# A change to a kernel

A Trainium2 kernel in raw Bass. Each change is traced through the code before it is run; then its result is given, and at the end why.

## The inputs

From the reference program:

~~~python
D_MODEL = 1024
BATCH = 1
SEQ = 256
DEPTH = 1
DEC_BATCH = 8
DEC_SEQ = 1
PAST_LEN = 2048
PAGE_SIZE = 128
N_META = 16
RET_HEADS = 4
RET_DK = 128
RET_DV = 256
RET_QK = RET_HEADS * RET_DK
RET_V = RET_HEADS * RET_DV
CHUNK = 128
LEAD_PAD = (-N_META) % CHUNK
ROPE_BASE = 10000.0
POOL_WINDOWS = (2, 4, 8, 16)
POOL_GROUPS = 4
POOL_GROUP_DIM = D_MODEL // 8
POOL_WIDTH = POOL_GROUPS * POOL_GROUP_DIM
POOL_BUF = max(POOL_WINDOWS) - 1
N_EXPERTS = 32
TOP_K = 4
D_FF = D_MODEL
SWIGLU_LIMIT = 7.0
SWIGLU_ALPHA = 1.702
MOE_BLOCK = 128
EPS = 1e-6
IN_WIDTHS = (RET_QK, RET_QK, RET_V, RET_V, POOL_WIDTH, D_MODEL, D_MODEL)
IN_TOTAL = sum(IN_WIDTHS)
IN_SPLITS = tuple(int(s) for s in np.cumsum(IN_WIDTHS)[:-1])
kernel_name = "gated_retention_pool_moe_step"
_drawn_inputs = setup_inputs
def setup_inputs(seed: int = 0) -> dict:
    key = jax.random.key(seed)
    ks = jax.random.split(key, 24)
    f32 = jnp.float32
    nrm = lambda k, shape, s: jax.random.normal(k, shape, f32) * s
    return {
        "x_prompt": nrm(ks[0], (BATCH, SEQ, D_MODEL), 1.0),
        "x_sample": nrm(ks[1], (DEC_BATCH, DEC_SEQ, D_MODEL), 1.0),
        "state_ret": nrm(ks[2], (DEPTH, DEC_BATCH, RET_HEADS, RET_DK, RET_DV), 0.5),
        "state_pool": nrm(ks[3], (DEPTH, DEC_BATCH, POOL_BUF, POOL_WIDTH), 1.0),
        "meta_tokens": nrm(ks[4], (N_META, D_MODEL), 1.0),
        "norm_mix": 1.0 + nrm(ks[5], (DEPTH, D_MODEL), 0.05),
        "w_in": nrm(ks[6], (DEPTH, D_MODEL, IN_TOTAL), D_MODEL ** -0.5),
        "ret_gn": 1.0 + nrm(ks[7], (DEPTH, RET_V), 0.05),
        "pool_w": nrm(ks[8], (DEPTH, POOL_GROUPS, POOL_GROUP_DIM, POOL_GROUP_DIM), POOL_GROUP_DIM ** -0.5),
        "pool_scale": 1.0 + nrm(ks[9], (DEPTH, POOL_WIDTH), 0.05),
        "w_ret_branch": nrm(ks[10], (DEPTH, RET_V, D_MODEL), RET_V ** -0.5),
        "w_pool_branch": nrm(ks[11], (DEPTH, POOL_WIDTH, D_MODEL), POOL_WIDTH ** -0.5),
        "w_out": nrm(ks[12], (DEPTH, D_MODEL, D_MODEL), D_MODEL ** -0.5),
        "norm_ffn": 1.0 + nrm(ks[13], (DEPTH, D_MODEL), 0.05),
        "w_router": nrm(ks[14], (DEPTH, D_MODEL, N_EXPERTS), D_MODEL ** -0.5),
        "b_router": nrm(ks[15], (DEPTH, N_EXPERTS), 0.01),
        "w_gate_up": nrm(ks[16], (DEPTH, N_EXPERTS, D_MODEL, 2 * D_FF), D_MODEL ** -0.5),
        "b_gate_up": nrm(ks[17], (DEPTH, N_EXPERTS, 2 * D_FF), 0.02),
        "w_down": nrm(ks[18], (DEPTH, N_EXPERTS, D_FF, D_MODEL), D_FF ** -0.5),
        "b_down": nrm(ks[19], (DEPTH, N_EXPERTS, D_MODEL), 0.02),
        "norm_final": 1.0 + nrm(ks[20], (D_MODEL,), 0.05),
    }
def setup_inputs(seed=0):
    import zlib
    import numpy as np
    out = dict(_drawn_inputs(seed))
    spreads = {}
    factors = {'b_gate_up': 5.648, 'b_down': 6.54}
    for name, (base, spread) in spreads.items():
        noise = np.random.default_rng([zlib.crc32(name.encode()), seed]).standard_normal(out[name].shape)
        drawn = base * np.exp(spread * noise) if base else spread * noise
        out[name] = __import__('jax').numpy.asarray(drawn.astype(out[name].dtype))
    for name, factor in factors.items():
        out[name] = (out[name] * factor).astype(out[name].dtype)
    return out
~~~

## The kernel

This version passes the check below. Parts that the changes do not touch are left out, as marked.

~~~python
from contextlib import ExitStack
import numpy as np
import concourse.bass as bass
from concourse import mybir
F32 = mybir.dt.float32
F32R = mybir.dt.float32r
I32 = mybir.dt.int32
U32 = mybir.dt.uint32
ALU = mybir.AluOpType
ACT = mybir.ActivationFunctionType
AX = mybir.AxisListType
P = 128
D = 1024
KD = D // P
WARM = 6
NPR, NS, NM = 256, 8, 16
NT = NPR + NS
# ... lines 18 to 22 left out
NE = 32
# ... lines 24 to 28 left out
EPS = 1e-6
# ... lines 30 to 104 left out
AUX_AT = {a: i for i, a in enumerate(AUX)}
# ... lines 106 to 122 left out
for _n, _w in (("ident", 128), ("eps", 4), ("before", 128), ("ones", 128), ("iota", CAP), ("experts", NE), ("passes", 8), ("fold", NE),
# ... lines 124 to 129 left out
def constants():
# ... lines 131 to 157 left out
    put("eps", EPS)
# ... lines 159 to 163 left out
def build(nc, ins, outs):
# ... lines 165 to 167 left out
    with ExitStack() as ctx:
        def sem(name):
            return ctx.enter_context(nc.semaphore(name))
# ... lines 171 to 211 left out
        def const(name):
            o, w = CONST[name]
            return consts[:, o:o + w] if o < N_KEPT else mix_consts[:, o - N_KEPT:o - N_KEPT + w]
        ident, ones = const("ident"), const("ones")
        z_T = sb("z_T", KD * NT).rearrange("p (k t) -> p k t", k=KD)
        y_T = z_T
        normed = sb("normed", 3 * D).rearrange("p (t d) -> p t d", t=3)
# ... lines 219 to 221 left out
        small = sb("small", 136)
        stats = small[:, 0:24].rearrange("p (h s) -> p h s", h=H)
        moments = small[:, 24:32].rearrange("p (h s) -> p h s", h=H)
        spread = small[:, 32:36]
        sumsq, rms, rstd = small[:, 40:44], small[:, 44:47], small[:, 48:51]
        top = small[:, 56:80].rearrange("p (t j) -> p t j", t=3)
        neg_top = small[:, 80:83]
        gate_sum, gate_rec = small[:, 84:87], small[:, 88:91]
        most = small[0:1, 92:93]
        beyond = small[0:1, 96:104]
        passes_f = small[0:1, 104:105]
        y_sums, y_sum = small[:, 112:118], small[:, 118:121]
        ffn_pairs = small[:, 128:136]
# ... lines 235 to 241 left out
        vk = in_late_ring(2 * D + 2 * H * DK + DV + 2 * DK)
# ... lines 243 to 250 left out
        tok = vk[:, 0:3 * D].rearrange("p (t d) -> p t d", t=3)
        v_tok = vk[:, 0:2 * D].rearrange("p (t v) -> p t v", t=2)
        k_tok = vk[:, 2 * D:2 * D + 2 * H * DK].rearrange("p (t d) -> p t d", t=2)
        small_rows = vk[:, 2 * D + 2 * H * DK:]
# ... lines 255 to 261 left out
        rows = rs[:, 0:D]
# ... lines 263 to 280 left out
        last_lo, last_hi = (sb(n, D, F32R, at_end) for n in ("last_lo", "last_hi"))
        at_end.close()
        assert 2 * KD * CAP == D
        act_T = sb("act_T", 2 * KD * CAP).rearrange("p (j k c) -> p j k c", j=2, k=KD)
        h_raw = sb("h_raw", D)[:, :]
# ... lines 286 to 288 left out
        out_hi, out_lo = sb("out_hi", D, F32R), sb("out_lo", D, F32R)
# ... lines 290 to 293 left out
        w_final = slot(FINAL_SLOT)[:, 0:D]
        g_T = sb("g_T", NT)
        g_b = sb("g_b", NT)
        hot_T, hot_last = (sb(n, NT, F32R) for n in ("hot_T", "hot_last"))
        slot_gates = sb("slot_gates", 4)
        slot_gate, slot_gate_last = (slot_gates[:, i:i + 1] for i in range(2))
        out_sq = sb("out_sq", D)[:, :]
# ... lines 301 to 305 left out
        psum = ctx.enter_context(nc.psum_tensor("psum", [P, 8, 512], F32))
# ... lines 307 to 310 left out
        Y_HALVES = [(n, t) for n in range(2) for t in (0, 1, 2)]
        x_in = [sem(f"x_in{t}") for t in range(3)]
        ident_in, consts_in, rows_in, hist_in, misc_in, final_in = (
            sem(n) for n in ("ident_in", "consts_in", "rows_in", "hist_in", "misc_in", "final_in"))
        wmix_in = [sem(f"wmix_in{s}") for s in range(MIX_SLOTS)]
        state_in = [sem(f"state_in{b}") for b in range(NS)]
        state_out = [sem(f"state_out{b}") for b in range(NS)]
        expert_in = [sem(f"expert_in{s}") for s in range(RING)]
        pair_in = [sem(f"pair_in{s}") for s in range(RING - 1)]
        stored, y_out = sem("stored"), sem("y_out")
        cleared, sq_done, rms_done, rstd_ready, rstd_turned = (
            sem(n) for n in ("cleared", "sq_done", "rms_done", "rstd_ready", "rstd_turned"))
        params_turned, params_ready, x_turned, u_ready, kept = (
            sem(n) for n in ("params_turned", "params_ready", "x_turned", "u_ready", "kept"))
        norm_in, norm_turned, norm_ready, few_turned, raw_scaled, few_scaled, first_half_in = (
            sem(n) for n in ("norm_in", "norm_turned", "norm_ready", "few_turned", "raw_scaled", "few_scaled",
                             "first_half_in"))
        tile_done, act_took, dve_took = sem("tile_done"), sem("act_took"), sem("dve_took")
        aux_done, aux_took, roped = sem("aux_done"), sem("aux_took"), sem("roped")
        pooled_ready, k_meta_ready, few_cleared = (sem(n) for n in ("pooled_ready", "k_meta_ready", "few_cleared"))
        v_saved, rank_one_ready, state_ready = (sem(n) for n in ("v_saved", "rank_one_ready", "state_ready"))
        spread_in = [sem(f"spread_in{s}") for s in range(4)]
        outer_read, o_s_ready, ret_out = sem("outer_read"), sem("o_s_ready"), sem("ret_out")
        spread_ready, spread_rooted = sem("spread_ready"), sem("spread_rooted")
        zeroed = sem("zeroed")
        y_squared, y_turned, xn_ready, router_ready, totals_done = (
            sem(n) for n in ("y_squared", "y_turned", "xn_ready", "router_ready", "totals_done"))
        squares_summed = sem("squares_summed")
        parts_done, parts_took = sem("parts_done"), sem("parts_took")
        logits_done, neg_ready, exp_ready, chosen_ready, placed, passes_ready, place_ready = (
            sem(n) for n in ("logits_done", "neg_ready", "exp_ready", "chosen_ready", "placed", "passes_ready",
                             "place_ready"))
        dve_step, act_step, pool_step = sem("dve_step"), sem("act_step"), sem("pool_step")
        used, half_done = sem("used"), sem("half_done")
        one_hot_ready, pair_hot_ready, gated_ready, gathered, x_ready = (
            sem(n) for n in ("one_hot_ready", "pair_hot_ready", "gated_ready", "gathered", "x_ready"))
        raw_ready, hidden_turned, hidden_took, silu_ready, act_ready = (
            sem(n) for n in ("raw_ready", "hidden_turned", "hidden_took", "silu_ready", "act_ready"))
        gate_biased, gate_clipped, up_clipped = sem("gate_biased"), sem("gate_clipped"), sem("up_clipped")
        down_half, out_ready, out_split, hot_ready = (sem(n) for n in ("down_half", "out_ready", "out_split", "hot_ready"))
        gates_turned, g_T_ready, g_b_ready, scattered, y_added = (
            sem(n) for n in ("gates_turned", "g_T_ready", "g_b_ready", "scattered", "y_added"))
        gated_turned = sem("gated_turned")
        y_first_ready = sem("y_first_ready")
        bias_in, last_in = sem("bias_in"), [sem(f"last_in{i}") for i in range(4)]
        later_in = [sem(f"later_in{i}") for i in range(3)]
# ... lines 357 to 364 stand in the diff
            def __call__(self, ins):
                self.n += 1
                ins.then_inc(self.s, 1)
                return ins
            def wait(self):
                self.eng.wait_ge(self.s, self.n + self.base)
        def wait_taken(eng, n):
            if n < T_YB:
                eng.wait_ge(act_took, n + 1)
            else:
                eng.wait_ge(dve_took, n - T_YB + 1)
        TILES = ((0, P), (P, P), (2 * P, NS))
        gu_w = ins["w_gate_up"].rearrange("l e (k p i) f -> (l e) p k (i f)", p=P, i=4)
        dn_w = ins["w_down"].rearrange("l e (k p i) f -> (l e) p k (i f)", p=P, i=4)
        def chunk_number(r, chunks, p, c):
            if chunks is HEAD:
                return PASS * r + c
            return PASS * r + len(BODY) * (p - 1) + len(HEAD) + c
        def wait_chunk(pe, r, p0, it, c):
            kind, s = signal(p0, c)
# ... lines 385 to 389 left out
        def load_chunk(sp, p0, p, c):
# ... lines 391 to 405 left out
            pieces = [0, D, 2 * D, 3 * D, 3 * D + 512, 4 * D] if final else [0, 2 * D, 4 * D]
            for i, (a, b) in enumerate(zip(pieces, pieces[1:])):
# ... lines 408 to 414 left out
        def _(sp):
# ... lines 416 to 486 left out
            def load_final(r):
                sp.wait_ge(used, PASS * r + PASS - RING + 1)
                sp.dma_start(w_final, ins["norm_final"].rearrange("(a d) -> a d", a=1).broadcast_to([P, D])).then_inc(
# ... lines 490 to 506 left out
            sp.wait_ge(y_s_ready, 1)
# ... lines 508 to 514 left out
        def _(pool):
            step = Steps(pool, pool_step)
            nc.gpsimd.memset(small[:, 0:4], 1.0).then_inc(cleared, 1)
            nc.gpsimd.memset(y_sums, 0.0).then_inc(zeroed, 1)
# ... lines 519 to 537 left out
            def rank_one(b):
                pool.wait_ge(spread_in[b % 4], 16 * (b // 4 + 1))
                nc.gpsimd.tensor_tensor(spread_v[:, b % 4], spread_v[:, b % 4],
                                        k_cols[:, :, b:b + 1].broadcast_to([P, H, DV]),
                                        ALU.mult).then_inc(rank_one_ready, 1)
# ... lines 543 to 553 left out
            nc.gpsimd.tensor_scalar(k_meta, k_few, const("meta_dec"), None, ALU.mult).then_inc(k_meta_ready, 1)
            step(nc.gpsimd.tensor_copy(k_cols, k_T[:, :, NPR:NT]))
            step.wait()
# ... lines 557 to 559 left out
            for g, w in enumerate(WINDOWS):
                pool.wait_ge(act_took, P0 + g + 1)
                src, lag = p_ext[:, g], 1
                for i in range(g + 1):
                    dst = win[:, i % 2]
                    step(nc.gpsimd.tensor_tensor(dst[:, 2 * lag - 1:n], src[:, 2 * lag - 1:n],
                                                 src[:, lag - 1:n - lag], ALU.add))
                    step.wait()
                    src, lag = dst, 2 * lag
                step(nc.gpsimd.tensor_scalar(src[:, NM:n], src[:, NM:n], 1.0 / w, None, ALU.mult))
                pool.wait_ge(aux_took, AUX_AT[("hist",)] + 1)
                step(nc.gpsimd.tensor_tensor(hist_sum[:, g], hist_sum[:, g], p_s[:, g], ALU.add))
                step.wait()
                step(nc.gpsimd.tensor_scalar(hist_sum[:, g], hist_sum[:, g], 1.0 / w, None, ALU.mult))
                step(nc.gpsimd.tensor_tensor(pooled[:, g, 0:NPR], src[:, NM:n], p_ext[:, g, NM:n], ALU.subtract))
                step.wait()
# ... lines 576 to 579 left out
            nc.gpsimd.tensor_tensor(w_router, w_router, norm_ffn.rearrange("p (k e) -> p k e", e=1).broadcast_to(
                [P, KD, NE]), ALU.mult).then_inc(router_ready, 1)
# ... lines 582 to 599 left out
        def _(pe):
# ... lines 601 to 682 left out
            def fold_parts():
                pe.wait_ge(parts_took, 1)
                for t in (0, 2, 1):
                    c0, n = TILES[t]
                    mm(psum[0:n, 3, t * NE:(t + 1) * NE], logit_parts[:, c0:c0 + n], const("fold"), start=t == 0, stop=False)
# ... lines 688 to 720 left out
            def turn_roots():
                pe.wait_ge(kept, 5)
                pe.wait_ge(rstd_ready, 1)
                for t, n in enumerate((P, P, few)):
                    last = mm(psum[:, 3, t * P:t * P + n], rstd[0:n, t:t + 1].broadcast_to([n, P]), ident[0:n, 0:n],
# ... lines 726 to 794 left out
            add_squares(squares_last, True).then_inc(squares_summed, 1)
            for t, (c0, n) in enumerate(TILES):
# ... lines 797 to 804 left out
            before = const("before")
# ... lines 806 to 814 left out
            def use_gate_up(r, p0, p, it, c, j, half):
# ... lines 816 to 824 left out
                for i, n in order[2 * half:2 * half + 2]:
                    x = x_last[:, 2 * k + i] if p0 == NPAIR - 1 and j == 1 else x_T[:, 2 * k + i, j]
                    gate, up = (slot(s)[:, i * UNIT + a + n * 512:i * UNIT + a + (n + 1) * 512] for a in (0, D))
# ... lines 828 to 834 left out
            def down_rows(slots, hidden, h, i, n):
                for j in range(2):
                    w = slot(slots[j])[:, i * D + n * 512:i * D + (n + 1) * 512]
# ... lines 838 to 849 left out
                order = [(i, n) for n in range(2) for i in range(4)] if h else [(i, n) for i in range(4)
                                                                              for n in range(2)]
                for i, n in order:
                    last = down_rows(slots, act_T, h, i, n)
                last.then_inc(used, 2)
            def use_last_down(r, c, hidden, piece):
                p = NPAIR - 1
                j, _, k = LAST[c]
                h = k // 2
                if piece == 0:
                    slots = down_there(r, p, 0, c)
                else:
                    slots = [chunk_slot(p, c + x) for x in range(2)]
                    if 2 * j + h < 3:
                        pe.wait_ge(later_in[2 * j + h], 32 * r + 32)
                if j == 1 and h == 0 and piece == 0:
                    for n in range(2):
                        pe.wait_ge(out_split, 2 * NPAIR * r + 2 * p + n)
                        for i in range(2):
                            last = down_rows(slots, hidden, h, i, n)
# ... lines 870 to 875 stand in the diff
                if piece == 1:
                    last.then_inc(used, 2)
            def turn_hidden(r, p, j):
                for m in range(KD):
                    if m % 4 == 0:
                        pe.wait_ge(raw_ready, 2 * NE * r + 4 * p + 2 * j + 1 + m // 4)
                    f0 = m // 4 * 4 * P + m % 4
                    last = pe.transpose(psum[:, 6 + m // 4, (m % 4) * P:(m % 4 + 1) * P],
                                        h_raw[:, f0:f0 - m % 4 + 4 * P:4], ident)
                last.then_inc(hidden_turned, 1)
            def gather(r, g, half, bank):
                if half == 0:
                    pe.wait_ge(one_hot_ready, GATHERS * r + g + 1)
                for k in range(4 * half, 4 * half + 4):
                    for t in range(3):
                        last = mm(psum[:, bank + half, (k % 4) * P:(k % 4 + 1) * P],
                                  normed[:, t, k * P:(k + 1) * P],
                                  one_hot[:, t].rearrange("p j c -> p (j c)"), start=t == 0, stop=t == 2)
                last.then_inc(gathered, 1)
            def turn_gates(r):
                pe.wait_ge(gates_ready, r + 1)
                for t, (c0, n) in enumerate(TILES):
# ... lines 898 to 903 left out
                last.then_inc(gated_turned, 1)
            def scatter(r, s, tiles, bias=False):
                for d in tiles:
                    if d >= 2:
                        pe.wait_ge(y_added, ADDS * r + KD * s + d)
                    o, c = psum[:, 6 + d % 2, 0:NT], slice(d * P, (d + 1) * P)
                    if bias:
                        mm(o, b_dn[0:NE, c], g_b[0:NE, :], start=True, stop=True).then_inc(scattered, 1)
                    else:
                        mm(o, out_hi[:, c], hot_T[:, :], start=True, stop=False)
                        mm(o, out_lo[:, c], hot_T[:, :], start=False, stop=True).then_inc(scattered, 1)
            def turn_y(t):
                c0, n = TILES[t]
                for d in range(KD):
                    mm(y_tok(t)[0:n, d * P:(d + 1) * P], y_T[:, d, c0:c0 + n], ident, start=d % 4 == 0, stop=False,
                       is_transpose=True)
            def top_up(n, t, hot, final):
                c0, rows_n = TILES[t]
                o, c = y_tok(t)[0:rows_n, n * 512:(n + 1) * 512], slice(n * 512, (n + 1) * 512)
                hi, lo = (last_hi, last_lo) if final else (out_hi, out_lo)
# ... lines 924 to 931 stand in the diff
                for d in range(KD):
                    if d >= 2:
                        pe.wait_ge(y_restored, KD * past + d - 1)
                    for t, (c0, n) in enumerate(TILES):
                        last = pe.transpose(psum[:, 4 + d % 2, c0:c0 + n], y_rows[t][0:n, d * P:(d + 1) * P], ident[0:n, 0:n])
                    last.then_inc(y_returned, 1)
            def load_passes():
                pe.wait_ge(passes_ready, 1)
                return pe.value_load(passes_i[0:1, 0:1], min_val=1, max_val=NPASS)
            def one_pass(r, known=None):
                if known is None:
                    pe.wait_ge(xn_ready, 3)
                gather(r, 0, 0, 4)
                if known is None:
                    count_tokens()
                for c in range(KC):
                    for half in range(2):
                        use_gate_up(r, 0, 0, 0, c, 0, half)
                    if c == 1:
                        gather(r, 0, 1, 4)
# ... lines 952 to 996 left out
                scatter(r, BIAS_AT - 1, range(KD), bias=True)
# ... lines 998 to 1034 left out
                for t in range(3):
                    top_up(0, t, hot_T, False)
# ... lines 1037 to 1040 left out
                top_up(1, 0, hot_T, False)
                return passes
            def finish(passes):
                for n, t in Y_HALVES:
                    if t == 0:
                        pe.wait_ge(out_split, 2 * NPAIR * passes + n)
                    top_up_last(n, t).then_inc(y_full, 1)
# ... lines 1048 to 1050 left out
            with pe.Else():
                with pe.Fori(0, NPASS - 1) as past:
                    r = past + 1
                    with pe.If(passes > r):
                        pe.wait_ge(out_split, 2 * NPAIR * r + 1)
                        for n, t in Y_HALVES:
# ... lines 1057 to 1063 left out
        def _(act_e):
            step = Steps(act_e, act_step)
            A = nc.scalar.activation
# ... lines 1067 to 1071 left out
            step(A(small[:, 1:2], small[:, 0:1], ACT.Sqrt))
            act_e.wait_ge(norm_ready, 1)
            for k in range(KD):
                act_e.wait_ge(x_turned, k // 2 * 2 + 2)
                A(x_raw[:, k, 0:NPR], psum[:, 4 + k // 2, (k % 2) * NPR:(k % 2 + 1) * NPR], ACT.Copy,
                  scale=norm_mix[:, k:k + 1]).then_inc(raw_scaled, 1)
            act_e.wait_ge(ident_in, 16)
            act_e.wait_ge(sq_done, 1)
            A(rms, sumsq[:, 0:3], ACT.Sqrt, bias=const("eps")[:, 0:1]).then_inc(rms_done, 1)
            for n in range(T_YB):
# ... lines 1082 to 1095 left out
                elif n < G0:
                    g = n - P0
                    nc.scalar.copy(p_ext[:, g, 0:NM], ps[:, NT:NA])
                    nc.scalar.copy(p_s[:, g], ps[:, NPR:NT])
                    last = nc.scalar.copy(p_ext[:, g, NM:], ps[:, 0:NPR])
                elif n < GA0:
                    last = A(z_T[:, n - G0], ps[:, 0:NT], ACT.Silu)
                elif n < GB0:
                    if n == GA0:
                        act_e.wait_ge(aux_took, AUX_AT[("o", 1)] + 1)
                    last = A(gate_a[:, n - GA0], ps[:, 0:NT], ACT.Sigmoid)
                elif n < N_IN:
                    last = A(gate_b[:, n - GB0], ps[:, 0:NT], ACT.Sigmoid)
                else:
                    g = n - T_POOL
                    last = A(pooled[:, g], ps[:, 0:NT], ACT.Copy, scale=pool_scale[:, g:g + 1])
                last.then_inc(act_took, 1)
                if n in ROOT_AFTER:
                    i = ROOT_AFTER[n]
                    heads = 1 if i == 2 else H
# ... lines 1116 to 1126 stand in the diff
                act_e.wait_ge(y_turned, t + 1)
                A(normed[0:n, t].rearrange("p (k i c) -> p k i c", k=2, i=4),
                  banks((4, 6, 0)[t], 2)[0:n].rearrange("p (k c i) -> p k i c", k=2, i=4), ACT.Copy,
                  scale=rstd[0:n, t:t + 1]).then_inc(xn_ready, 1)
            def exponents():
                act_e.wait_ge(neg_ready, 1)
                for t, (_, n) in enumerate(TILES):
                    A(expd[0:n, t], logits[0:n, t], ACT.Exp, bias=neg_top[0:n, t:t + 1]).then_inc(exp_ready, 1)
                A(sumsq[0:1, 0:1], sumsq[0:1, 0:1], ACT.Silu).then_inc(out_split, 1)
            def take_hidden(r, p, j, last, again=True):
                act_e.wait_ge(half_done, NE * r + 2 * p + j + 1)
                if again:
                    act_e.wait_ge(hidden_turned, NE * r + 2 * p + j)
                nc.scalar.copy(h_raw[:, 0:512], psum[:, 2 * j]).then_inc(raw_ready, 1)
                act_e.wait_ge(used, last + 1)
                nc.scalar.copy(h_raw[:, 512:D], psum[:, 2 * j + 1]).then_inc(raw_ready, 1)
            def silu(r, p, j):
                act_e.wait_ge(gate_clipped, NE * r + 2 * p + j + 1)
                A(hs, hg, ACT.Silu, scale=ALPHA).then_inc(silu_ready, 1)
            def take_gates(r, p, bank, gate):
                act_e.wait_ge(gated_turned, NPAIR * r + p + 1)
                A(g_T[:, :], psum[:, bank, 0:NT], ACT.Copy, accum_out=gate).then_inc(g_T_ready, 1)
            def take_down(r, p, last, gate, hi=out_hi):
                act_e.wait_ge(down_half, NPAIR * r + p + 1)
                act_e.wait_ge(g_T_ready, NPAIR * r + p + 1)
                A(hi[:, 0:512], psum[:, 4], ACT.Copy, scale=gate).then_inc(out_ready, 1)
                act_e.wait_ge(used, last + 1)
                A(hi[:, 512:D], psum[:, 5], ACT.Copy, scale=gate).then_inc(out_ready, 1)
# ... lines 1155 to 1157 left out
            def one_pass(r, known=None):
# ... lines 1159 to 1170 left out
                    take_down(r, p - 1, chunk_number(r, BODY, p, 2 * KC - 1), slot_gate)
                    take_hidden(r, p, 1, chunk_number(r, BODY, p, 3 * KC - 1))
                    silu(r, p, 1)
                p = NPAIR - 1
                take_hidden(r, p, 0, chunk_number(r, LAST, p, KC - 1))
                take_gates(r, p - 1, 4, slot_gate)
                silu(r, p, 0)
                act_e.wait_ge(hot_ready, NPAIR * r + p)
                take_gates(r, p, 5, slot_gate_last)
                take_hidden(r, p, 1, chunk_number(r, LAST, p, 2 * KC - 1))
                silu(r, p, 1)
                passes = load_passes() if known is None else known
                A(small[:, 1:2], small[:, 0:1], ACT.Sqrt)
                take_down(r, p - 1, chunk_number(r, LAST, p, 3 * KC - 1), slot_gate)
                take_down(r, p, chunk_number(r, LAST, p, 4 * KC - 1), slot_gate_last, last_hi)
                return passes
            def finish(passes):
                for i, (n, t) in enumerate(Y_HALVES):
                    rows_n = TILES[t][1]
                    c = slice(n * 512, (n + 1) * 512)
# ... lines 1191 to 1198 stand in the diff
                act_e.wait_ge(y_ready, 1)
                act_e.dma_start(y_prompt[0, P:2 * P, :], normed[:, 1, :]).then_inc(y_out, 16)
            passes = one_pass(0)
            with act_e.If(passes < 2):
                finish(1)
            with act_e.Else():
                with act_e.Fori(0, NPASS - 1) as past:
                    r = past + 1
                    with act_e.If(passes > r):
                        act_e.wait_ge(y_whole, r)
                        for t, (_, n) in enumerate(TILES):
                            nc.scalar.copy(y_rows[t][0:n], y_tok(t)[0:n]).then_inc(y_kept, 1)
                        one_pass(r, passes)
                finish(passes)
        @block.vector
        def _(dve):
            V = nc.vector
            step = Steps(dve, dve_step)
            def aux(a):
                i = AUX_AT[a]
# ... lines 1219 to 1221 left out
                if kind == "v":
                    c = slice(a[1] * P, (a[1] + 1) * P)
                    V.tensor_tensor(v_tok[:, :, c], ps[:, 0:2 * P].rearrange("p (t c) -> p t c", t=2),
                                    rstd[:, 0:2].rearrange("p (t c) -> p t c", c=1).broadcast_to([P, 2, P]), ALU.mult)
                    h, v = a[1] // 2, a[1] % 2
                    last = V.tensor_scalar(v_few[32 * h:32 * h + NS + NM, v * P:(v + 1) * P],
                                           ps[0:NS + NM, 2 * P:3 * P], rstd[0:NS + NM, 2:3], None, ALU.mult)
                elif kind == "k":
                    j = a[1]
                    c = slice(j * P, (j + 1) * P)
                    V.tensor_scalar(k_tok[:, :, c], ps[:, 0:2 * P].rearrange("p (t c) -> p t c", t=2),
                                    const("k_dec")[:, j:j + 1], None, ALU.mult)
# ... lines 1234 to 1239 left out
                elif kind == "hist":
                    for g, w in enumerate(WINDOWS):
                        rows_g = ps[:, g * P:g * P + NS * PBUF].rearrange("p (b t) -> p b t", b=NS)
                        last = V.tensor_reduce(hist_sum[:, g], rows_g[:, :, PBUF - w + 1:], AX.X, ALU.add)
                elif kind == "s_meta":
                    last = V.tensor_copy(ret_s[:, 0], psum[:, bank:bank + H, 0:DV])
                elif kind == "score":
                    c = a[1]
                    V.tensor_tensor(qd[:, c], q_T[:, :, c * P:(c + 1) * P],
                                    const("q_dec").rearrange("p (h i) -> p h i", h=H), ALU.mult)
                    last = V.tensor_tensor(scores[:, c].rearrange("p h i -> p (h i)"), ps, const("mask"), ALU.mult)
                elif kind == "s_next":
                    c = a[1]
                    for h in range(H):
                        last = V.scalar_tensor_tensor(ret_s[:, 1 - c, h], ret_s[:, c, h], CHUNK_DEC[h],
                                                      banks(bank, 2)[:, h * DV:(h + 1) * DV], ALU.mult, ALU.add)
# ... lines 1256 to 1260 left out
                elif kind == "z_s":
                    dve.wait_ge(act_took, GA0)
                    z_s = z_T[:, :, NPR:NT].rearrange("p (h v) b -> p h v b", v=2)
                    step(V.tensor_tensor(z_s, z_s, ps[:, 0:2 * P].rearrange("p (v h c) -> p h v c", v=2, h=H)[
                        :, :, :, 0:NS], ALU.mult))
                    step.wait()
                    last = V.tensor_tensor(z_T[:, :, NPR:NT], z_T[:, :, NPR:NT], gn_w.rearrange(
                        "p (k b) -> p k b", b=1).broadcast_to([P, KD, NS]), ALU.mult)
                elif kind == "z":
                    j = a[1]
                    last = V.scalar_tensor_tensor(z_T[:, j, 0:NPR], ps[:, 0:NPR], gn_w[:, j:j + 1], z_T[:, j, 0:NPR],
                                                  ALU.mult, ALU.mult)
                last.then_inc(aux_took, 1)
            def next_state(b):
                dve.wait_ge(state_in[b], 16)
                dve.wait_ge(rank_one_ready, b + 1)
                for h in range(H):
                    last = V.scalar_tensor_tensor(state_s(b)[:, h], state_s(b)[:, h], STEP_DEC[h],
                                                  spread_v[:, b % 4, h], ALU.mult, ALU.add)
                last.then_inc(state_ready, 1)
            def group_norm(i, ps, heads):
                for h in range(heads):
                    step(V.bn_stats(stats[:, h], ps[:, h * DV:(h + 1) * DV]))
                step.wait()
# ... lines 1285 to 1288 left out
                step(V.reciprocal(spread[:, 0:heads], spread[:, 0:heads]))
                step.wait()
                for h in range(heads):
                    last = V.tensor_scalar(normed[:, i, h * DV:(h + 1) * DV], ps[:, h * DV:(h + 1) * DV],
                                           moments[:, h, 0:1], spread[:, h:h + 1], ALU.subtract, ALU.mult)
# ... lines 1294 to 1304 left out
            V.tensor_tensor(x_raw[:, :, NPR:NA], psum[:, 3, 0:KD * few].rearrange("p (k c) -> p k c", k=KD),
                            norm_mix.rearrange("p (k c) -> p k c", c=1).broadcast_to([P, KD, few]),
                            ALU.mult).then_inc(few_scaled, 1)
            for n in range(2):
                step(V.bn_stats(row_stats[:, 2, n], tok[:, 2, n * 512:(n + 1) * 512]))
            step.wait()
            for t in range(3):
                step(V.bn_aggr(row_moments[:, t], row_stats[:, t].rearrange("p n s -> p (n s)")))
            step.wait()
            step(V.tensor_tensor(sumsq[:, 0:3], row_moments[:, :, 0], row_moments[:, :, 0], ALU.mult))
            step.wait()
            V.tensor_tensor(sumsq[:, 0:3], sumsq[:, 0:3], row_moments[:, :, 1], ALU.add).then_inc(sq_done, 1)
# ... lines 1317 to 1322 left out
            dve.wait_ge(rms_done, 1)
            V.reciprocal(rstd, rms).then_inc(rstd_ready, 1)
# ... lines 1325 to 1327 left out
            for k in range(KD):
# ... lines 1329 to 1331 left out
                V.tensor_tensor(u_T[:, k], x_raw[:, k], psum[:, 3, 0:NA], ALU.mult).then_inc(u_ready, 1)
            dve.wait_ge(rstd_ready, 1)
            for n in range(T_OUT):
                if K0 <= n < P0:
# ... lines 1336 to 1342 left out
                    step(V.scalar_tensor_tensor(x, x, s, const("cos")[:, 0:w], ALU.mult, ALU.mult))
                    step(V.scalar_tensor_tensor(y, y, s, const("sin")[:, 0:w], ALU.mult, ALU.mult))
                    step.wait()
                    if j < H:
                        V.tensor_tensor(k_T[:, j], x, y, ALU.add).then_inc(roped, 1)
                    else:
# ... lines 1349 to 1352 left out
                        step(V.tensor_tensor(own, x[:, NPR:NT], y[:, NPR:NT], ALU.add))
                        V.tensor_tensor(q_T[:, h], x[:, 0:NT], y[:, 0:NT], ALU.add).then_inc(roped, 1)
                        if h == H - 1:
                            dve.wait_ge(roped, 8)
                elif T_YB <= n < T_YA:
# ... lines 1358 to 1360 left out
                    V.tensor_tensor(gate_b[:, d], psum[:, n % 3, 0:NT], gate_b[:, d], ALU.mult).then_inc(dve_took, 1)
                elif T_YA <= n:
# ... lines 1363 to 1366 left out
                    step(V.tensor_tensor(gate_a[:, d], psum[:, n % 3, 0:NT], gate_a[:, d], ALU.mult))
                    step.wait()
                    V.tensor_tensor(gate_a[:, d], gate_a[:, d], gate_b[:, d], ALU.add).then_inc(dve_took, 1)
                for a in AUX_AFTER[n]:
                    aux(a)
                if 24 <= n < 24 + NS:
                    next_state(n - 24)
                if n == 33:
                    dve.wait_ge(outer_read, NS)
                    group_norm(2, psum[:, 3, 0:DV], 1).then_inc(o_s_ready, 1)
            for n in range(T_OUT, T_END):
                d = n - T_OUT
                dve.wait_ge(tile_done, n + 1)
                if d == 0:
                    dve.wait_ge(zeroed, 6)
                V.tensor_tensor(y_T[:, d], psum[:, n % 3, 0:NT], x_kept[:, d, 0:NT], ALU.add).then_inc(dve_took, 1)
                dve.wait_ge(dve_took, n - T_YB + 1)
                if 0 < d < KD - 1:
                    step(V.tensor_tensor(squares_last[:, 0:NT], y_T[:, d], y_T[:, d], ALU.mult))
                    step.wait()
                    V.tensor_tensor(squares_sum[:, 0:NT], squares_sum[:, 0:NT], squares_last[:, 0:NT], ALU.add).then_inc(y_squared, 1)
# ... lines 1388 to 1395 stand in the diff
                step(V.scalar_tensor_tensor(logits[0:n, t], psum[0:n, 3, t * NE:(t + 1) * NE], rstd[0:n, t:t + 1],
                                            b_router[0:n, :], ALU.mult, ALU.add))
            step.wait()
            for t, (_, n) in enumerate(TILES):
                step(V.max(top[0:n, t], logits[0:n, t]))
            step.wait()
            for t, (_, n) in enumerate(TILES):
                step(V.max_index(top_i[0:n, t], top[0:n, t], logits[0:n, t]))
            step.wait()
            step(V.tensor_copy(top_f[:, :, :], top_i[:, :, :]))
            step.wait()
            step(V.tensor_tensor(match,
                                 const("experts").rearrange("p (t j e) -> p t j e", t=1, j=1).broadcast_to(
                                     [P, 3, TOPK, NE]),
                                 top_f[:, :, 0:TOPK].rearrange("p t (j e) -> p t j e", e=1).broadcast_to(
                                     [P, 3, TOPK, NE]), ALU.is_equal))
            step.wait()
            V.tensor_reduce(chosen[:, :, :], match.rearrange("p t j e -> p t e j"), AX.X, ALU.add).then_inc(
                chosen_ready, 1)
            dve.wait_ge(chosen_ready, 1)
            step(V.tensor_scalar(place[:, :, 1:NE + 1], chosen[:, :, :], -FAR, FAR, ALU.mult, ALU.add))
            step.wait()
            dve.wait_ge(placed, 1)
            step(V.tensor_tensor(place[:, :, 1:NE + 1], place[:, :, 1:NE + 1],
                                 psum[:, 2, 0:3 * NE].rearrange("p (t e) -> p t e", t=3), ALU.add))
            step.wait()
            iota = const("iota").rearrange("p (t j c) -> p t j c", t=1, j=1).broadcast_to([P, 3, 2, CAP])
# ... lines 1423 to 1427 left out
            def take_one_x(half, bank, j, to):
                k = slice(4 * half, 4 * half + 4)
                return V.tensor_tensor(to[:, k], psum[:, bank + half].rearrange("p (k j c) -> p k j c", k=4, j=2)[:, :, j],
                                       ffn_pairs[:, k].rearrange("p (k c) -> p k c", c=1).broadcast_to([P, 4, CAP]),
                                       ALU.mult)
# ... lines 1433 to 1443 left out
            for t, (_, n) in enumerate(TILES):
                last = V.tensor_scalar(neg_top[0:n, t:t + 1], top[0:n, t, 0:1], -1.0, None, ALU.mult)
# ... lines 1446 to 1450 left out
            step.wait()
            step(V.tensor_scalar(beyond, const("passes")[0:1], most, None, ALU.is_lt))
            step.wait()
            step(V.tensor_reduce(passes_f, beyond, AX.X, ALU.add))
            step.wait()
# ... lines 1456 to 1458 left out
            step(V.tensor_tensor(gates[:, :, :], expd[:, :, :], chosen[:, :, :], ALU.mult))
            step.wait()
            step(V.tensor_reduce(gate_sum, gates[:, :, :], AX.X, ALU.add))
            step.wait()
            step(V.tensor_scalar(gate_sum, gate_sum, 1e-30, None, ALU.max))
            step.wait()
            step(V.reciprocal(gate_rec, gate_sum))
            step.wait()
            V.tensor_tensor(gates[:, :, :], gates[:, :, :],
                            gate_rec.rearrange("p (t a) -> p t a", a=1).broadcast_to([P, 3, NE]),
                            ALU.mult).then_inc(gates_ready, 1)
            dve.wait_ge(gates_ready, 1)
            V.tensor_scalar(gates_s[:, :, :], gates[:, :, :], 1.0 / ALPHA, None, ALU.mult).then_inc(y_added, 1)
            dve.wait_ge(y_added, 1)
            take_first_x(0, 1)
            def bias(e, m0):
# ... lines 1475 to 1479 left out
            def take_down(r, p, gate, hi=out_hi, lo=out_lo):
                for n in range(2):
                    c = slice(n * 512, (n + 1) * 512)
                    dve.wait_ge(out_ready, 2 * NPAIR * r + 2 * p + 1 + n)
                    V.scalar_tensor_tensor(lo[:, c], psum[:, 4 + n], gate, hi[:, c].bitcast(F32), ALU.mult,
# ... lines 1485 to 1488 left out
            def gate_pair(r, p):
                same_place(pair_hot, 2 * p + 1).then_inc(pair_hot_ready, 1)
                dve.wait_ge(pair_hot_ready, NPAIR * r + p + 1)
                V.tensor_tensor(gated, pair_hot, gates_s[:, :, bass.ds(2 * p, 2)].rearrange(
                    "p t (j c) -> p t j c", c=1).broadcast_to([P, 3, 2, CAP]), ALU.mult).then_inc(gated_ready, 1)
            def before_silu(r, p, j):
# ... lines 1495 to 1497 left out
                V.tensor_tensor(hg, turned[:, :, 0], bias(e, 0), ALU.add).then_inc(gate_biased, 1)
                V.tensor_tensor(hu, turned[:, :, 1], bias(e, KD), ALU.add).then_inc(hidden_took, 1)
# ... lines 1500 to 1503 left out
            def after_silu(r, p, j, hidden):
# ... lines 1505 to 1507 left out
                V.scalar_tensor_tensor(hidden[:, j], hu, 1.0, hs, ALU.add, ALU.mult).then_inc(act_ready, 1)
            def add_scattered(r, n, tiles=range(KD)):
                for d in tiles:
                    dve.wait_ge(scattered, ADDS * r + KD * n + d + 1)
                    V.tensor_tensor(y_T[:, d], y_T[:, d], psum[:, 6 + d % 2, 0:NT], ALU.add).then_inc(y_added, 1)
# ... lines 1513 to 1515 left out
            def one_pass(r, known=None):
# ... lines 1517 to 1524 left out
                def body(p, added, last=False):
# ... lines 1526 to 1537 left out
                    take_hot(r, p - 1, hot_T)
# ... lines 1539 to 1543 left out
                with dve.Fori(1, BIAS_AT) as p:
                    body(p, 0)
                add_scattered(r, BIAS_AT - 1)
                with dve.Fori(BIAS_AT, NPAIR - 2) as p:
                    body(p, 1)
                body(NPAIR - 2, 1, True)
                p = NPAIR - 1
                before_silu(r, p - 1, 1)
                after_silu(r, p - 1, 1, act_T)
                gate_pair(r, p - 1)
                before_silu(r, p, 0)
                after_silu(r, p, 0, act_last)
                take_hot(r, p - 1, hot_T)
                dve.wait_ge(gated_turned, NPAIR * r + p)
                gate_pair(r, p)
                take_hot(r, p, hot_last)
                before_silu(r, p, 1)
                after_silu(r, p, 1, act_last)
                take_down(r, p - 1, slot_gate)
                take_down(r, p, slot_gate_last, last_hi, last_lo)
                return load_passes() if known is None else known
            def finish(passes):
                dve.wait_ge(final_in, 16 * passes)
                for i, (n, t) in enumerate(Y_HALVES):
                    c = slice(n * 512, (n + 1) * 512)
# ... lines 1569 to 1579 stand in the diff
                V.tensor_scalar(normed[0:NS, 2], normed[0:NS, 2], rstd[0:NS, 2:3], None, ALU.mult).then_inc(y_s_ready, 1)
            passes = one_pass(0)
            with dve.If(passes < 2):
                finish(1)
            with dve.Else():
                with dve.Fori(0, NPASS - 1) as past:
                    r = past + 1
                    with dve.If(passes > r):
                        V.tensor_scalar(place[:, :, :], place[:, :, :], float(CAP), None, ALU.subtract).then_inc(
                            place_ready, 1)
                        dve.wait_ge(place_ready, r)
                        dve.wait_ge(y_whole, r)
                        choose_first()
                        for d in range(KD):
                            dve.wait_ge(y_returned, KD * past + d + 1)
                            V.tensor_copy(y_T[:, d], psum[:, 4 + d % 2, 0:NT]).then_inc(y_restored, 1)
                        for half in range(2):
                            take_first_x(r, half)
                        one_pass(r, passes)
                finish(passes)
_INS = ["x_prompt", "x_sample", "state_ret", "state_pool", "meta_tokens", "norm_mix", "w_in", "ret_gn", "pool_w",
        "pool_scale", "w_ret_branch", "w_pool_branch", "w_out", "norm_ffn", "w_router", "b_router", "w_gate_up",
        "b_gate_up", "w_down", "b_down", "norm_final"]
_OUTS = [(1, NPR, D), (NS, 1, D), (1, 1, H, DK, DV), (1, 1, PBUF, PG * P), (1, NS, H, DK, DV), (1, NS, PBUF, PG * P)]
def kernel(**inputs):
# ... lines 1605 to 1611 left out
    outs = [nc.dram_tensor(f"out_{i}", s, F32, kind="ExternalOutput").ap() for i, s in enumerate(_OUTS)]
# ... lines 1613 to 1615 left out
~~~

## The check

Each version is built for the chip and then run in the instruction-level simulator with its race detector on. The run must end, and the outputs must be finite and agree with the reference within bounds. A version can fail by a data race, a semaphore race, a deadlock, NaN or inf, wrong values, a read of memory that it has not written, or a refusal by the build. The simulator fills memory that was never written with NaN and refuses most reads of bytes that still belong to an earlier tile. The race detector takes semaphore waits and drains, with what follows from them, as order. Queue order serves between TensorE's matmuls and transposes, except in the row-tile case below; on another engine it does not order a compute instruction's write after an earlier compute instruction's read, whatever the distance. It also counts as data races, when nothing orders them, two engines on one PSUM bank and 32-partition quadrant, reads included; two matmuls from different row tiles of one tiling mode into one bank and quadrant; and two Pool instructions in which different Q7 cores both read or both write the same 16 partitions, the cores being counted from each operand's start partition. A wait on an engine's compute instruction covers its earlier compute instructions. Most reads of SBUF or PSUM bytes last written under another tensor's name are refused, padding included.

## Change 1, to the kernel above

~~~diff
--- before.py
+++ after.py
@@ -357,8 +357,8 @@
         x_second_ready = sem("x_second_ready")
         y_whole, y_kept, y_returned, y_restored = (sem(n) for n in ("y_whole", "y_kept", "y_returned", "y_restored"))
         ffn_in, b_gu_in, gates_ready = (sem(n) for n in ("ffn_in", "b_gu_in", "gates_ready"))
-        y_full, y_sq, y_summed, y_weighted, y_rms, y_rstd, y_ready, y_s_ready = (
-            sem(n) for n in ("y_full", "y_sq", "y_summed", "y_weighted", "y_rms", "y_rstd", "y_ready", "y_s_ready"))
+        y_full, y_sq, y_summed, y_weighted, y_rstd, y_ready, y_s_ready = (
+            sem(n) for n in ("y_full", "y_sq", "y_summed", "y_weighted", "y_rstd", "y_ready", "y_s_ready"))
         class Steps:
             def __init__(self, eng, s):
                 self.eng, self.s, self.n, self.base = eng, s, 0, 0
@@ -870,6 +870,8 @@
                 else:
                     for i in (2 * piece, 2 * piece + 1):
                         for n in range(2):
+                            if j == 1 and h == 1 and i == 3:
+                                top_up(1, 1 + n, hot_T, False)
                             if j == 1 and h == 1 and 0 < i + n and (n == 0 or i == 3):
                                 pe.wait_ge(last_in[i - 1 + n], 32 * r + 32)
                             last = down_rows(slots, hidden, h, i, n)
@@ -924,8 +926,6 @@
                 mm(o, hot[:, c0:c0 + rows_n], hi[:, c], start=False, stop=False)
                 return mm(o, hot[:, c0:c0 + rows_n], lo[:, c], start=False, stop=final)
             def top_up_last(n, t):
-                if n == 1 and t > 0:
-                    top_up(n, t, hot_T, False)
                 return top_up(n, t, hot_last, True)
             def y_back(past):
                 pe.wait_ge(y_kept, 3 * past + 3)
@@ -1116,11 +1116,9 @@
                     act_e.wait_ge(spread_ready, i + 1)
                     A(spread[:, 0:heads], moments[:, 0:heads, 1], ACT.Sqrt, bias=const("eps")[:, 0:1]).then_inc(
                         spread_rooted, 1)
-            A(small[:, 1:2], small[:, 0:1], ACT.Sqrt)
+            A(small[:, 1:2], small[:, 0:1], ACT.Exp)
             act_e.wait_ge(parts_done, 1)
             nc.scalar.copy(logit_parts[:, :], psum[:, 7, 0:NT]).then_inc(parts_took, 1)
-            act_e.wait_ge(squares_summed, 1)
-            A(rms, psum[:, 3, 3 * NE:3 * NE + 3], ACT.Sqrt, bias=const("eps")[:, 0:1], scale=1.0 / D).then_inc(rms_done, 1)
             act_e.wait_ge(zeroed, 6)
             act_e.wait_ge(rstd_ready, 2)
             for t, (_, n) in enumerate(TILES):
@@ -1191,8 +1189,6 @@
                     act_e.wait_ge(y_full, i + 1)
                     A(y_squares[t][0:rows_n, c], y_tok(t)[0:rows_n, c], ACT.Square,
                       accum_out=y_sums[0:rows_n, 3 * n + t:3 * n + t + 1]).then_inc(y_sq, 1)
-                act_e.wait_ge(y_summed, 1)
-                A(rms, y_sum, ACT.Sqrt, bias=const("eps")[:, 0:1], scale=1.0 / D).then_inc(y_rms, 1)
                 act_e.wait_ge(y_weighted, 6)
                 act_e.wait_ge(y_rstd, 1)
                 A(normed[:, 1], normed[:, 1], ACT.Copy, scale=rstd[:, 1:2]).then_inc(y_ready, 1)
@@ -1388,8 +1384,10 @@
                     dve.wait_ge(y_squared, d + 1)
                 else:
                     V.tensor_tensor((squares_last if d else squares_sum)[:, 0:NT], y_T[:, d], y_T[:, d], ALU.mult).then_inc(y_squared, 1)
-            dve.wait_ge(rms_done, 2)
-            V.reciprocal(rstd, rms).then_inc(rstd_ready, 1)
+            dve.wait_ge(squares_summed, 1)
+            step(V.tensor_scalar(rms, psum[:, 3, 3 * NE:3 * NE + 3], 1.0 / D, EPS, ALU.mult, ALU.add))
+            step.wait()
+            V.tensor_scalar(rstd, rms, -0.5, None, ALU.mult).then_inc(rstd_ready, 1)
             dve.wait_ge(rstd_ready, 2)
             dve.wait_ge(logits_done, 1)
             for t, (_, n) in enumerate(TILES):
@@ -1569,11 +1567,12 @@
                     rows_n = TILES[t][1]
                     dve.wait_ge(y_sq, i + 1)
                     if i == 5:
-                        V.tensor_tensor(y_sum, y_sums[:, 0:3], y_sums[:, 3:6], ALU.add).then_inc(y_summed, 1)
+                        V.scalar_tensor_tensor(y_sum, y_sums[:, 0:3], EPS * D, y_sums[:, 3:6], ALU.add, ALU.add).then_inc(
+                            y_summed, 1)
+                        dve.wait_ge(y_summed, 1)
+                        V.tensor_scalar(rstd, y_sum, -0.5, D ** 0.5, ALU.mult, ALU.mult).then_inc(y_rstd, 1)
                     V.tensor_tensor(normed[0:rows_n, t, c], y_tok(t)[0:rows_n, c], w_final[0:rows_n, c], ALU.mult).then_inc(
                         y_weighted, 1)
-                dve.wait_ge(y_rms, 1)
-                V.reciprocal(rstd, rms).then_inc(y_rstd, 1)
                 dve.wait_ge(y_weighted, 6)
                 dve.wait_ge(y_rstd, 1)
                 V.tensor_scalar(normed[:, 0], normed[:, 0], rstd[:, 0:1], None, ALU.mult).then_inc(y_first_ready, 1)
~~~

### Trace

1. Hunks in order.
 - Declarations: `y_rms` leaves the semaphore list and its tuple.
 - PE, `use_last_down`: at `j == 1 and h == 1 and i == 3`, adds `top_up(1, 1 + n, hot_T, False)`. Touches `y_tok(1)` and `y_tok(2)`, second halves, plus `out_hi`, `out_lo`, `hot_T`.
 - PE, `top_up_last`: drops those two calls.
 - ACT, before the router: the dummy `Sqrt` becomes `Exp`; the wait on `squares_summed` and the `Sqrt` into `rms` (second `rms_done`) go.
 - ACT, `finish`: the wait on `y_summed` and the `Sqrt` into `rms` (`y_rms`) go.
 - DVE, before the router: waits `squares_summed`, writes `rms` from `psum[:, 3, 96:99]`, then `rstd` from `rms`.
 - DVE, `finish`: `y_sum` gains `EPS * D`; `rstd` comes from `y_sum` inside the loop at `i == 5`; the old reciprocal goes.

2. Semaphore names. `y_rms` was waited on only by `dve.wait_ge(y_rms, 1)` and incremented only by the removed ACT line; both are gone. In the printed code `rms_done` is waited to 1 (kept, incremented by the first `Sqrt`) and to 2 (removed). No printed wait lacks its increment.

3. Moved `top_up` calls: are their operands ready? At piece 1, `i` is 2 and 3. Trip `i=3, n=0` runs `top_up(1, 1)`, and `i=3, n=1` runs `top_up(1, 2)`. They read columns 512 to 1023 of `out_hi` and `out_lo`, holding pair `NPAIR - 2`. Earlier, in `j == 1, h == 0, piece == 0`, PE runs `pe.wait_ge(out_split, 2 * NPAIR * r + 2 * p + n)` with `p = NPAIR - 1`. `exponents` gives `out_split` one extra increment. In pass 0 the value for n=1 is 2p+1, which is that one plus two for each of p pairs, so both halves of pair p-1 are split. The increments in DVE's `take_down` are left out, but the same threshold form appears in `finish` as `2 * NPAIR * passes + n`, which agrees with one extra plus two per pair. The order j=1, h=0 before j=1, h=1 depends on `LAST`, which is not printed.

4. Do the moved sums land on prepared PSUM, and exactly once? In `one_pass`, `top_up(0, t, hot_T, False)` is printed before lines left out, and `top_up(1, 0, hot_T, False)` after them. The old code added `(1,1)` and `(1,2)` once per `top_up_last` over `Y_HALVES`; the new code adds them once in the last down chunk. The total is unchanged. The top-up uses `start=False`, so it clears no bits, and it accumulates onto what `turn_y` put there. The call site of `turn_y` and the body of `y_tok` are left out, so the bank question cannot be settled from printed lines. Nothing printed shows another engine on those banks at that point.

5. ACT's new `Exp` on `small[:, 1:2]`. It reads `small[:, 0:1]`, set to 1.0 by Pool's `memset` with `cleared`, and read earlier by ACT's first dummy `Sqrt`. The value is e, and column 1 is scratch. The next ACT work here is Copy, which the Trainium skill's ScalarE page lists as filler in every table set. Only table timing changes; the later real `Exp` in `exponents` is ordered by `neg_ready` as before.

6. DVE reading PSUM bank 3. `add_squares(squares_last, True).then_inc(squares_summed, 1)` is on the PE instruction itself, so DVE's `dve.wait_ge(squares_summed, 1)` covers it and the earlier matmuls. The operand is one PSUM input with SBUF output and two immediates, which is legal for VectorE. The columns are 3·32 to 3·32+2, the same ones ACT used to read with the same partitions. Could a PE write to bank 3 still follow? `fold_parts` writes bank 3, and its call site is left out. It waits only for `parts_took`, which ACT still gives before anything else. The removed ACT read had the same lower bound, `squares_summed`. This question stays open at most as a possible race, not a shown one.

7. Hazards on `rms` and `rstd`. ACT's first write to `rms` is covered by `rms_done` 1. DVE's earlier `reciprocal(rstd, rms)` completed under `dve.wait_ge(rstd_ready, 1)`. The new write and read of `rms` are separated by `step.wait()`. The new `rstd` write increments `rstd_ready` to 2, which DVE and ACT both wait for. Synchronisation closes.

8. The arithmetic of that pair. First instruction: `rms = (sum · 1/D) + EPS`, the mean square plus epsilon, by `ALU.mult, ALU.add`. Before the change ACT produced sqrt(mean + eps) and DVE its reciprocal. So the second instruction must yield (mean + eps) to the power of minus one half. The line is `V.tensor_scalar(rstd, rms, -0.5, None, ALU.mult)`. Is -0.5 an exponent here? The operator is `mult`, so the result is `-0.5 · rms`. With a mean square of 1.0, the right `rstd` is 1.0 and the computed one is -0.5. With 4.0, 0.5 is wanted and -2.0 comes out. The sign is wrong for every row, always.

9. Consequences upstream of the end. `logits` are `psum · rstd + b_router`, so they are negated and rescaled. `V.max` then picks mostly the smallest true logits, and the wrong experts are chosen. `normed` for the expert inputs is scaled by the same negative `rstd`. Does anything become non-finite? `expd` uses `neg_top`, so the exponents do not exceed zero in argument; `gate_sum` is clipped to at least 1e-30; the pass count is loaded with bounds 1 to `NPASS`. The run continues with finite but wrong numbers.

10. The final norm. `y_sum = (y_sums[0:3] + EPS·D) + y_sums[3:6]`, the sum of squares plus EPS·D. The wanted value is D^0.5 times that sum to the power of minus one half. The line is `V.tensor_scalar(rstd, y_sum, -0.5, D ** 0.5, ALU.mult, ALU.mult)`, so it gives -0.5 · 32 · y_sum = -16 · y_sum. With a mean square of 1, `y_sum` is about 1024 and `rstd` about -16384 instead of 1. fp32 holds this easily. Unused partitions of `y_sums` come from `memset(y_sums, 0.0)`, so no unwritten read occurs.

11. Ordering in `finish`. At `i == 5`, `dve.wait_ge(y_sq, 6)` covers all six accumulations. `y_summed` is incremented by the DVE instruction and waited for by DVE itself, to 1, before `rstd`. ACT's remaining `act_e.wait_ge(y_rstd, 1)` is met. `y_sum` is separate from `y_sums` (columns 118 to 120 against 112 to 117). No cycle: ACT's squares precede and depend only on `y_full`.

12. Weighing. The certain fault is the multiplication standing where a power belongs, in two places (steps 8 and 10), met on every schedule and every row. It makes both token outputs wrong by sign and by orders of magnitude. The possible bank-3 conflict (step 6) and the bank placement of the moved top-ups (step 4) rest on lines left out and are not shown. The forecast is a completed run with finite, wrong values in the prompt and sample outputs.

Verdict before the run: it gives wrong values (chance of passing: 2 in 100).

### Result

The version produced NaN or inf.

~~~text
NonfiniteError: dt.float32@small_set:[[136, 128], [1, 1]]_acted has 128 nonfinite elements, 100%
~~~

## Trying a fix

The message names an activation output in `small`: row step 136, 128 partitions, one column, all nonfinite. That fits `A(small[:, 1:2], small[:, 0:1], ACT.Exp)`. Its input is no longer the 1.0 of `memset(small[:, 0:4], 1.0)`: `stats` is `small[:, 0:24]`, and `V.bn_stats(stats[:, h], ...)` in `group_norm` overwrites column 0. With `DV` = 256 that column likely holds an element count, 128 for each half of the row. `Sqrt` of it is finite; exp(128) exceeds fp32. The change of `Sqrt` to `Exp` set this off. The warm-up needs a small finite input that nothing overwrites: `const("eps")`, already used as bias by this engine, serves, and needs no moved tiles. The two `-0.5` lines of steps 8 and 10 also need `ALU.pow`, or wrong values follow.

~~~diff
--- before.py
+++ after.py
@@ -1117,5 +1117,5 @@
                     A(spread[:, 0:heads], moments[:, 0:heads, 1], ACT.Sqrt, bias=const("eps")[:, 0:1]).then_inc(
                         spread_rooted, 1)
-            A(small[:, 1:2], small[:, 0:1], ACT.Exp)
+            A(small[:, 1:2], const("eps")[:, 0:1], ACT.Exp)
             act_e.wait_ge(parts_done, 1)
             nc.scalar.copy(logit_parts[:, :], psum[:, 7, 0:NT]).then_inc(parts_took, 1)
@@ -1388,5 +1388,5 @@
             step(V.tensor_scalar(rms, psum[:, 3, 3 * NE:3 * NE + 3], 1.0 / D, EPS, ALU.mult, ALU.add))
             step.wait()
-            V.tensor_scalar(rstd, rms, -0.5, None, ALU.mult).then_inc(rstd_ready, 1)
+            V.tensor_scalar(rstd, rms, -0.5, None, ALU.pow).then_inc(rstd_ready, 1)
             dve.wait_ge(rstd_ready, 2)
             dve.wait_ge(logits_done, 1)
@@ -1571,5 +1571,5 @@
                             y_summed, 1)
                         dve.wait_ge(y_summed, 1)
-                        V.tensor_scalar(rstd, y_sum, -0.5, D ** 0.5, ALU.mult, ALU.mult).then_inc(y_rstd, 1)
+                        V.tensor_scalar(rstd, y_sum, -0.5, D ** 0.5, ALU.pow, ALU.mult).then_inc(y_rstd, 1)
                     V.tensor_tensor(normed[0:rows_n, t, c], y_tok(t)[0:rows_n, c], w_final[0:rows_n, c], ALU.mult).then_inc(
                         y_weighted, 1)
~~~

The warm-up becomes exp(1e-6), about 1, on every partition. The two powers give (mean + EPS) to -0.5, the second as 32 times the sum, with EPS·D added, to -0.5; both bases are positive. No semaphore or count changes. Risks are whether the build takes `ALU.pow`, and a fault that the early stop hid: the moved `top_up` calls or the vector read of PSUM bank 3, both resting on left-out lines. These look less likely than a pass. Chance of passing: 85 in 100.

The patched version was refused by the build.

~~~text
DOES NOT COMPILE: (TensorScalarPtr: I-7625)Source Kernel "kernel:"File "kernel.py",line 1390 [INTERNAL_ERROR] [NCC_IXCG864] ISA check failed
 6# 0x0000561094B4A59B in bin/walrus_driver
[cut]
~~~

### A second try, on top of the first

The first try's cause is neither confirmed nor refuted, since this version never ran; its patch fell short. The message names line 1390 of the patched file, counted from the hunk headers `V.tensor_scalar(rstd, rms, -0.5, None, ALU.pow)`, and a `TensorScalarPtr` that fails the ISA check; the text is cut after the stack. The form passed the build with `ALU.mult`, so `ALU.pow` is what the check refuses; the same operator in `finish` is likely refused as well. The vector engine can instead take the inverse root with operators already in use. Averaging s with x/s approaches the root of x from any positive start, and `reciprocal` of s ends it. `spread` is free scratch by then. `finish` is traced twice, so its steps need a count starting at 0 in each branch: a fresh `Steps` on `y_summed`.

~~~diff
--- before.py
+++ after.py
@@ -1211,4 +1211,16 @@
             V = nc.vector
             step = Steps(dve, dve_step)
+            def inverse_root(x, turn):
+                root = spread[:, 0:3]
+                turn(V.tensor_scalar(root, x, 0.5, 0.5, ALU.mult, ALU.add))
+                turn.wait()
+                for _ in range(10):
+                    turn(V.reciprocal(rstd, root))
+                    turn.wait()
+                    turn(V.scalar_tensor_tensor(rstd, x, 0.5, rstd, ALU.mult, ALU.mult))
+                    turn.wait()
+                    turn(V.scalar_tensor_tensor(root, root, 0.5, rstd, ALU.mult, ALU.add))
+                    turn.wait()
+                return V.reciprocal(rstd, root)
             def aux(a):
                 i = AUX_AT[a]
@@ -1388,5 +1400,5 @@
             step(V.tensor_scalar(rms, psum[:, 3, 3 * NE:3 * NE + 3], 1.0 / D, EPS, ALU.mult, ALU.add))
             step.wait()
-            V.tensor_scalar(rstd, rms, -0.5, None, ALU.pow).then_inc(rstd_ready, 1)
+            inverse_root(rms, step).then_inc(rstd_ready, 1)
             dve.wait_ge(rstd_ready, 2)
             dve.wait_ge(logits_done, 1)
@@ -1568,8 +1580,10 @@
                     dve.wait_ge(y_sq, i + 1)
                     if i == 5:
-                        V.scalar_tensor_tensor(y_sum, y_sums[:, 0:3], EPS * D, y_sums[:, 3:6], ALU.add, ALU.add).then_inc(
-                            y_summed, 1)
-                        dve.wait_ge(y_summed, 1)
-                        V.tensor_scalar(rstd, y_sum, -0.5, D ** 0.5, ALU.pow, ALU.mult).then_inc(y_rstd, 1)
+                        turn = Steps(dve, y_summed)
+                        turn(V.scalar_tensor_tensor(y_sum, y_sums[:, 0:3], EPS * D, y_sums[:, 3:6], ALU.add, ALU.add))
+                        turn.wait()
+                        turn(V.tensor_scalar(rms, y_sum, 1.0 / D, None, ALU.mult))
+                        turn.wait()
+                        inverse_root(rms, turn).then_inc(y_rstd, 1)
                     V.tensor_tensor(normed[0:rows_n, t, c], y_tok(t)[0:rows_n, c], w_final[0:rows_n, c], ALU.mult).then_inc(
                         y_weighted, 1)
~~~

Only operators that the kernel already builds remain. Ten averagings from (x + 1)/2 reach fp32 accuracy for mean squares from about 0.0001 to 10,000; rows without a token stay positive and finite. Every step waits for the one before, and `y_summed` has no other printed user. New risks are a left-out reader of `spread` or `rms` and a left-out count on `dve_step`. The moved `top_up` calls and the vector read of bank 3 remain untested, so a hidden fault could still show. Chance of passing: 83 in 100.

The patched version passed the check.

The pass confirms the three replaced lines together; none was tested alone, and the patched version was not run on a chip. It cures both faults: the preload input is constant, and the inverse roots come from averaging. That `ALU.pow` is refused in `finish` too was never tested. The vector engine keeps the root work but gives up the short two-instruction form for chains of 33 dependent instructions before the router and 34 in `finish`; `inverse_root` makes 32 of each. The first try's sentence that the two `-0.5` lines need `ALU.pow` was too strong, since this version passes without it. The `ACT.Sqrt` preload in `one_pass` still reads the stale `small[:, 0:1]`.

## Why change 1 failed

The value a preload computes is decided by the last writer of its input through any view of the buffer, which follows from the printed slices of `small`. Here the printed later writer of column 0 is `V.bn_stats`, through the view `stats`. That it leaves a count of 128 there is inferred, since no printed line gives the layout of its output. Before the change only the function protected the line: Sqrt of such a count is finite, while Exp exceeds fp32 above about 88.7.

The second fault follows from the operator: `-0.5` under `ALU.mult` is a factor, not an exponent. The build refused `ALU.pow` for the first of the two lines.

On a chip (not run) this inf would land in `small[:, 1:2]`, which no printed line reads afterwards, so only the checker objects to it. The version would still give wrong values there through `-0.5` with `ALU.mult`.

The trace in hindsight. Step 5 went wrong: "It reads `small[:, 0:1]`, set to 1.0 by Pool's `memset`" and "The value is e". It took the memset for the last write and called column 1 scratch without listing the views of `small`. Its "Only table timing changes" is false as well, because the computed value became non-finite. The call `group_norm(2, psum[:, 3, 0:DV], 1)` comes at `n == 33`, before the preload's place in the program's phases.

Step 9 looked for non-finite values only downstream of `rstd`, so it missed the Exp, and its "The run continues with finite but wrong numbers" is false. Step 12's forecast of a completed run with finite values rests on the same omission and is false too.

Steps 8 and 10 name a real second fault, which by its arithmetic gives wrong values; the run stopped before any output was compared. The patched version replaces both lines with `inverse_root`, which uses no power operator.

To carry over. When a table-preload activation changes function, trace the last writer of its dummy input through every overlapping view of the buffer, and evaluate the new function on that value. A leftover that is harmless under Sqrt can overflow under Exp.
